# A change to a kernel

A Trainium2 kernel in raw Bass. Each change is traced through the code before it is run; then its result is given, and at the end why.

## The inputs

From the reference program:

~~~python
D_MODEL = 1024
BATCH = 1
SEQ = 512
DEPTH = 1
HEAD_DIM = 64
ATTN_HEADS = 8
ATTN_KV_HEADS = 2
ATTN_WIDTH = ATTN_HEADS * HEAD_DIM
KV_WIDTH = ATTN_KV_HEADS * HEAD_DIM
WINDOW = 128
BLOCK = 128
RWKV_HEADS = 8
RWKV_WIDTH = RWKV_HEADS * HEAD_DIM
MIX_WIDTH = ATTN_WIDTH + RWKV_WIDTH
DECAY_LORA = 64
ICLR_LORA = 64
GATE_LORA = 128
ATTN_COLS = ATTN_WIDTH + 2 * KV_WIDTH
RWKV_COLS = 3 * RWKV_WIDTH + DECAY_LORA + ICLR_LORA + GATE_LORA
IN_COLS = ATTN_COLS + RWKV_COLS
PEER_HEADS = 8
PEER_NKEYS = 128
PEER_EXPERTS = PEER_NKEYS * PEER_NKEYS
PEER_QDIM = 256
PEER_HALF = PEER_QDIM // 2
PEER_TOPK = 16
PEER_CHUNK = 128
LN_EPS = 1e-5
GN_EPS = 64e-5
kernel_name = 'hymba_swa_sink_rwkv7_peer_deepnorm_adaln'
_drawn_inputs = setup_inputs
def setup_inputs(seed: int = 0) -> dict:
    key = jax.random.key(seed)
    ks = jax.random.split(key, 32)
    L, D = DEPTH, D_MODEL
    beta = (8.0 * DEPTH) ** -0.25
    nrm = lambda i, shape, sc: jax.random.normal(ks[i], shape, jnp.float32) * sc
    uni = lambda i, shape, lo, hi: jax.random.uniform(ks[i], shape, jnp.float32, lo, hi)
    return {
        'x': nrm(0, (BATCH, SEQ, D), 1.0),
        'c': nrm(1, (BATCH, D), 1.0),
        'ada_w': nrm(2, (L, D, 6 * D), 0.5 * D ** -0.5),
        'ada_b': nrm(3, (L, 6 * D), 0.02),
        'w_in': nrm(4, (L, D, IN_COLS), D ** -0.5),
        'attn_sink': nrm(5, (L, ATTN_HEADS), 1.0),
        'shift_mu': uni(6, (L, RWKV_COLS), 0.0, 1.0),
        'decay_w0': uni(7, (L, RWKV_WIDTH), -6.0, 1.0),
        'decay_w2': nrm(8, (L, DECAY_LORA, RWKV_WIDTH), 0.5 * DECAY_LORA ** -0.5),
        'iclr_a0': nrm(9, (L, RWKV_WIDTH), 0.5),
        'iclr_a2': nrm(10, (L, ICLR_LORA, RWKV_WIDTH), 0.5 * ICLR_LORA ** -0.5),
        'gate_g2': nrm(11, (L, GATE_LORA, RWKV_WIDTH), GATE_LORA ** -0.5),
        'k_k': 0.85 + nrm(12, (L, RWKV_WIDTH), 0.05),
        'k_a': 1.0 + nrm(13, (L, RWKV_WIDTH), 0.05),
        'r_k': nrm(14, (L, RWKV_HEADS, HEAD_DIM), 0.1),
        'lnx_g': 1.0 + nrm(15, (L, RWKV_WIDTH), 0.05),
        'lnx_b': nrm(16, (L, RWKV_WIDTH), 0.02),
        'w_out': nrm(17, (L, MIX_WIDTH, D), beta * MIX_WIDTH ** -0.5),
        'ln1_g': 1.0 + nrm(18, (L, D), 0.05),
        'ln1_b': nrm(19, (L, D), 0.02),
        'peer_wq': nrm(20, (L, D, PEER_HEADS * PEER_QDIM), D ** -0.5),
        'peer_subkeys': nrm(21, (L, PEER_HEADS, 2, PEER_NKEYS, PEER_HALF), PEER_HALF ** -0.5),
        'peer_u': nrm(22, (L, PEER_EXPERTS, D), D ** -0.5),
        'peer_v': nrm(23, (L, PEER_EXPERTS, D), beta),
        'ln2_g': 1.0 + nrm(24, (L, D), 0.05),
        'ln2_b': nrm(25, (L, D), 0.02),
    }
def setup_inputs(seed=0):
    import zlib
    import numpy as np
    out = dict(_drawn_inputs(seed))
    spreads = {}
    factors = {'ada_b': 3.45,
     'attn_sink': 21.866,
     'decay_w2': 8.0,
     'iclr_a0': 3.979,
     'iclr_a2': 3.739,
     'k_k': 31.046,
     'k_a': 7.782,
     'r_k': 2.736,
     'lnx_g': 8.0,
     'lnx_b': 41.765,
     'ln2_b': 2.812}
    for name, (base, spread) in spreads.items():
        noise = np.random.default_rng([zlib.crc32(name.encode()), seed]).standard_normal(out[name].shape)
        drawn = base * np.exp(spread * noise) if base else spread * noise
        out[name] = __import__('jax').numpy.asarray(drawn.astype(out[name].dtype))
    for name, factor in factors.items():
        out[name] = (out[name] * factor).astype(out[name].dtype)
    return out
~~~

## The kernel

This version passes the check below. Parts that the changes do not touch are left out, as marked.

~~~python
import concourse.bass as bass
from concourse import mybir
from contextlib import ExitStack
import math
D = 1024
T = 512
P = 128
KD = D // P
NT = T // P
HD = 64
HEADS = 8
PAIRS = HEADS // 2
ATTN_COLS = 768
RW_TILES = 14
# ... lines 15 to 18 left out
START = 8
# ... lines 20 to 30 left out
R_C, R_ADAB, R_MU, R_W0, R_A0, R_KK, R_KA, R_RK, R_LXG, R_LXB = 0, 8, 56, 70, 74, 78, 82, 86, 90, 94
N_ROWS = 98
class Tally:
    def __init__(self, sem):
        self.sem, self.base, self.local, self.loop = sem, START, 0, None
    def value(self):
        turns = 0 if self.loop is None else self.loop[0] * self.loop[1]
        return turns + (self.base + self.local)
    def inc(self, ins):
        ins.then_inc(self.sem, 1)
        self.local += 1
        return ins
    def enter(self, i, per):
        self.base, self.local, self.loop = self.base + self.local, 0, (i, per)
    def leave(self, turns):
        assert self.local == self.loop[1], (self.local, self.loop[1])
        self.base, self.local, self.loop = self.base + turns * self.local, 0, None
def stepper(eng, tally):
    def step(ins):
        tally.inc(ins)
        eng.wait_ge(tally.sem, tally.value())
    return step
def hybrid_layer(nc, x, c, ada_w, ada_b, w_in, attn_sink, shift_mu, decay_w0, decay_w2, iclr_a0, iclr_a2,
# ... lines 54 to 56 left out
    with ctx:
        held, phase = [], [1]
        starters = (nc.sync, nc.scalar, nc.vector, nc.gpsimd, nc.tensor)
        def sem(name):
            held.append(nc.alloc_semaphore(f"{name}_{phase[0]}"))
            starters[len(held) % len(starters)].sem_inc(held[-1], START)
            return held[-1]
# ... lines 64 to 68 left out
        def keep(name, shape, dt=F32):
            return ctx.enter_context(nc.sbuf_tensor(name, shape, dt))
        bank = ctx.enter_context(nc.psum_tensor("bank", [P, 8 * 512], F32))
        banks = [bank[:, 512 * i:512 * i + 512] for i in range(8)]
        ident = keep("ident", [P, P])
        par = keep("par", [P, N_ROWS])
        mod = keep("mod", [P, 32])
        gt2 = keep("gt2", [P, D])
        wide = keep("wide", [P, KD, T])
        gt1 = keep("gt1", [P, D])
        x1_kept = nc.dram_tensor("x1_kept", [NT, P, D], F32, kind="Internal").ap()
        gates = nc.dram_tensor("gates", [P, T // TB, NKEYS, TB], F32, kind="Internal").ap()
        mix = ExitStack()
        mix.__enter__()
        def mk(name, shape, dt=F32):
            return mix.enter_context(nc.sbuf_tensor(name, shape, dt))
        diag2 = mk("diag2", [P, P])
        qT = mk("qT", [P, 4, T])
        kT = mk("kT", [P, 2, P + T])
        vtok = mk("vtok", [P, 1 + NT, P])
        PM = mk("PM", [P, RW_TILES, T])
# ... lines 90 to 92 left out
        AI = mk("AI", [P, PAIRS, T])
        GG = mk("GG", [P, PAIRS, T])
        KN = mk("KN", [P, PAIRS, T])
        BO = mk("BO", [P, PAIRS, T])
        PL = mk("PL", [P, PAIRS, T // CH])
# ... lines 98 to 102 left out
        hh = keep("hh", [P, KD, T], F32R)
        hl = keep("hl", [P, KD, T], F32R)
        ring = keep("ring", [P, 4 * AHEAD, T])
# ... lines 106 to 111 left out
        emit_experts(nc, bank, banks, sem, locals())
def emit_projections(nc, banks, sem, v):
    (x, c, ada_w, ada_b, w_in, shift_mu, decay_w0, decay_w2, iclr_a0, iclr_a2, gate_g2, k_k, k_a, r_k, lnx_g,
     lnx_b) = (v[n] for n in ("x", "c", "ada_w", "ada_b", "w_in", "shift_mu", "decay_w0", "decay_w2", "iclr_a0",
                              "iclr_a2", "gate_g2", "k_k", "k_a", "r_k", "lnx_g", "lnx_b"))
    (ident, par, mod, gt1, gt2, diag2, qT, kT, vtok, PM, SW, CS, AI, GG, KN, BO, PL) = (
        v[n] for n in ("ident", "par", "mod", "gt1", "gt2", "diag2", "qT", "kT", "vtok", "PM", "SW", "CS", "AI",
                       "GG", "KN", "BO", "PL"))
    ctx = ExitStack()
    with ctx:
        def sb(name, shape, dt=F32):
            return ctx.enter_context(nc.sbuf_tensor(name, shape, dt))
# ... lines 124 to 129 stand in the diff
        ada = [sb(f"ada{i}", [P, KD, 512]) for i in range(2)]
        wt = [sb(f"wt{i}", [P, KD, P]) for i in range(2)]
# ... lines 132 to 137 stand in the diff
        x_in = [sem(f"x_in{i}") for i in range(2)]
        ada_in = [sem(f"ada_in{i}") for i in range(2)]
        wt_in = [sem(f"wt_in{i}") for i in range(2)]
        gb_in = sem("gb_in")
        consts, rows_up, par_up, silu_up = sem("consts"), sem("rows_up"), sem("par_up"), sem("silu_up")
# ... lines 143 to 152 stand in the diff
        cs_scan, csm_up, exp_up, nk_up = sem("cs_scan"), sem("csm_up"), sem("exp_up"), sem("nk_up")
        wv = w_in.rearrange("o (k p) n -> p (o k) n", p=P)
        av = ada_w.rearrange("o (k p) n -> p (o k) n", p=P)
# ... lines 156 to 162 stand in the diff
        def _(sp):
            for name, src, n in (("c", c, 8), ("ada_b", ada_b, 48), ("mu", shift_mu, 14), ("w0", decay_w0, 4),
                                 ("a0", iclr_a0, 4), ("kk", k_k, 4), ("ka", k_a, 4), ("rk", r_k, 4),
                                 ("lxg", lnx_g, 4), ("lxb", lnx_b, 4)):
                at = {"c": R_C, "ada_b": R_ADAB, "mu": R_MU, "w0": R_W0, "a0": R_A0, "kk": R_KK, "ka": R_KA,
                      "rk": R_RK, "lxg": R_LXG, "lxb": R_LXB}[name]
                flat = src.rearrange("o h d -> (o h d)") if name == "rk" else src.rearrange("o n -> (o n)")
                sp.dma_start(rows[at:at + n, :], flat.rearrange("(n p) -> n p", p=P)).then_inc(rows_in, 16)
            for t in range(NT):
                if t >= 2:
                    sp.wait_ge(xt_up, START + 2 * (t - 1))
# ... lines 174 to 180 stand in the diff
            sp.dma_start(g2[:, :], gate_g2[0, :, :]).then_inc(lora_in, 16)
# ... lines 182 to 192 stand in the diff
                    sp.dma_start(wt[n][:, :, :], wv[:, :, bass.ds((i * 2 + n) * P, P)]).then_inc(wt_in[n], 16)
            for n in range(2):
                sp.wait_ge(proj_up, START + 17 + n)
                for d in range(2):
                    sp.dma_start(wt[n][:, :, 64 * d:64 * d + 64], wv[:, :, 512 + 64 * n:576 + 64 * n])\
# ... lines 198 to 209 stand in the diff
            step = stepper(pool, Tally(p_pool))
            step(pool.memset(ident[:, :], 0.0))
            pool.affine_select(out=ident[:, :], in_=ident[:, :], compare_op=ALU.not_equal, fill=1.0, base=0,
                               pattern=[[-1, P]], channel_multiplier=1).then_inc(consts, 1)
            step(pool.memset(diag2[:, :], 1.0))
            d2 = diag2[:, :].rearrange("p (b w) -> p b w", b=2)
            step(pool.affine_select(out=d2, in_=d2, compare_op=ALU.is_ge, fill=0.0, base=0,
                                    pattern=[[-CH, 2], [0, CH]], channel_multiplier=1))
            pool.affine_select(out=d2, in_=d2, compare_op=ALU.is_ge, fill=0.0, base=CH - 1,
                               pattern=[[CH, 2], [0, CH]], channel_multiplier=-1).then_inc(consts, 1)
            step(pool.memset(keepm[:, :], 1.0))
# ... lines 221 to 226 stand in the diff
                    pool.wait_ge(ss_up, START + p - 1)
                pool.tensor_tensor(tmp[p % 2][:, :], KN[:, p, :], KN[:, p, :], ALU.mult).then_inc(sq_up, 1)
            for p in range(PAIRS):
                pool.wait_ge(cs_scan, START + p + 1)
                pool.tensor_tensor(SW[:, p, :], CS[:, p, :], SW[:, p, :], ALU.subtract).then_inc(csm_up, 1)
            for p in range(PAIRS):
                pool.wait_ge(kp_up, START + PAIRS + p + 1)
                if p >= 2:
                    pool.wait_ge(bsum_up, START + p - 1)
                pool.tensor_tensor(tmp[2 + p % 2][:, :], PM[:, p, :], PM[:, 4 + p, :], ALU.mult).then_inc(rk_up, 1)
            for p in range(PAIRS):
                pool.wait_ge(exp_up, START + 3 * PAIRS)
                pool.wait_ge(nk_up, START + 2 * p + 2)
                pool.tensor_tensor(AI[:, p, :], AI[:, p, :], CS[:, p, :], ALU.mult).then_inc(p_pool, 1)
            for p in range(PAIRS):
                pool.wait_ge(rk_up, START + p + 1)
                pool.tensor_tensor(PM[:, 4 + p, :], PM[:, 4 + p, :], CS[:, p, :], ALU.mult).then_inc(p_pool, 1)
        @block.scalar
        def _(act):
            act.wait_ge(rows_up, START + 1)
            act.activation(par[:, :], banks[7][:, 0:N_ROWS], ACT.Copy).then_inc(par_up, 1)
            act.wait_ge(par_up, START + 1)
            act.activation(csT[:, :], par[:, R_C:R_C + KD], ACT.Sigmoid).then_inc(silu_up, 1)
# ... lines 250 to 256 left out
            for n in range(2):
                act.wait_ge(proj_up, START + n + 1)
                act.activation(PM[:, 12 + n, :], banks[n][:, :], ACT.Copy, scale=omu[:, 12 + n:13 + n])\
                    .then_inc(proj_scaled, 1)
            act.wait_ge(proj_mixed, START + 2)
            act.activation(PM[0:64, 12, :], PM[0:64, 12, :], ACT.Tanh).then_inc(lora_act, 1)
            act.activation(PM[:, 13, :], PM[:, 13, :], ACT.Sigmoid).then_inc(lora_act, 1)
            for p in range(PAIRS):
                for j, (dst, row) in enumerate(((SW, R_W0), (AI, R_A0), (GG, None))):
# ... lines 266 to 268 left out
                    if row is None:
                        act.activation(dst[:, p, :], src, ACT.Copy).then_inc(z_used, 1)
                    else:
                        act.activation(dst[:, p, :], src, ACT.Sigmoid, bias=par[:, row + p:row + p + 1])\
                            .then_inc(z_used, 1)
            with act.Fori(0, 6) as i:
                for n in range(2):
                    act.wait_ge(proj_up, START + 2 * i + (3 + n))
                    act.activation(PM[:, bass.ds(2 * i + n, 1), :].rearrange("p o t -> p (o t)"), banks[n][:, :],
                                   ACT.Copy, scale=omu[:, bass.ds(2 * i + n, 1)]).then_inc(proj_scaled, 1)
            with act.Fori(0, 2) as i:
                for n in range(2):
                    act.wait_ge(proj_up, START + 2 * i + (15 + n))
                    act.activation(qT[:, bass.ds(2 * i + n, 1), :].rearrange("p o t -> p (o t)"), banks[n][:, :],
                                   ACT.Copy, scale=HD ** -0.5).then_inc(proj_scaled, 1)
            for n in range(2):
                act.wait_ge(proj_up, START + 19 + n)
                act.activation(kT[:, n, P:], banks[n][:, :], ACT.Copy).then_inc(proj_scaled, 1)
            act.wait_ge(proj_up, START + 21)
            act.activation(vtok[:, 1:, :], banks[0][:, :].rearrange("p (t n) -> p t n", t=NT), ACT.Copy)\
                .then_inc(proj_scaled, 1)
# ... lines 290 to 300 left out
        def _(pe):
            pe.wait_ge(rows_in, START + 160)
            pe.wait_ge(consts, START + 1)
            pe.transpose(banks[7][:, 0:N_ROWS], rows[0:N_ROWS, :], ident[0:N_ROWS, 0:N_ROWS]).then_inc(rows_up, 1)
            for t in range(NT):
                pe.wait_ge(x_in[t % 2], START + 16 * (t // 2 + 1))
                for h in range(2):
                    n = 2 * t + h
                    if n >= 4:
                        pe.wait_ge(xt_used, START + n - 3)
                    for k in range(4):
                        last = pe.transpose(banks[2 + n % 4][:, k * P:(k + 1) * P],
# ... lines 313 to 327 stand in the diff
                    last = pe.matmul(banks[slot][:, :], wt[slot][:, k, :], hT[:, k, :], start=(k == 0),
                                     stop=(k == KD - 1))
                last.then_inc(proj_up, 1)
            for n in range(2):
                pe.wait_ge(wt_in[n], START + 16)
                project(n, n)
            pe.wait_ge(lora_in, START + 48)
            pe.wait_ge(lora_act, START + 2)
            for p in range(PAIRS):
                for j in range(3):
                    n = 3 * p + j
                    if n >= 2:
                        pe.wait_ge(z_used, START + n - 1)
                    cols = slice(p * P, (p + 1) * P)
# ... lines 342 to 352 stand in the diff
                    pe.wait_ge(proj_scaled, START + 2 * i + (13 + n))
                    pe.wait_ge(proj_mixed, START + 14)
                    project(n, None)
            for p in range(PAIRS):
                if p == 0:
                    pe.wait_ge(consts, START + 5)
                pe.wait_ge(sq_up, START + p + 1)
                if p >= 2:
                    pe.wait_ge(ss_max, START + p - 1)
                pe.matmul(banks[4 + p % 2][:, :], diag2[:, :], tmp[p % 2][:, :], start=True, stop=True)\
                    .then_inc(ss_up, 1)
            for n in range(2):
                pe.wait_ge(wt_in[n], START + 16 * 9 + 32)
                pe.wait_ge(proj_scaled, START + 17 + n)
                project(n, None)
            pe.wait_ge(wt_in[0], START + 16 * 9 + 48)
            pe.wait_ge(proj_scaled, START + 19)
            for t in range(NT):
                for k in range(KD):
# ... lines 372 to 377 stand in the diff
                if p >= 2:
# ... lines 379 to 395 stand in the diff
        @block.vector
        def _(dve):
            tally = Tally(p_dve)
            step = stepper(dve, tally)
            dve.wait_ge(par_up, START + 1)
            dve.wait_ge(silu_up, START + 1)
            dve.tensor_tensor(csT[:, :], csT[:, :], par[:, R_C:R_C + KD], ALU.mult).then_inc(silu_up, 1)
            dve.tensor_scalar(omu[:, :], par[:, R_MU:R_MU + RW_TILES], -1.0, 1.0, ALU.mult, ALU.add)\
# ... lines 404 to 409 stand in the diff
            dve.wait_ge(cols_used, START + 1)
            step(dve.tensor_scalar(mod[:, 8:16], mod[:, 8:16], 1.0, None, ALU.add))
            dve.wait_ge(xt_used, START + 8)
            for k in range(KD):
                dve.tensor_scalar(hT[:, k, :], hT[:, k, :], mod[:, 8 + k:9 + k], mod[:, k:k + 1],
                                  ALU.mult, ALU.add).then_inc(h_up, 1)
            for n in range(2):
                dve.wait_ge(proj_scaled, START + n + 1)
# ... lines 418 to 430 stand in the diff
            for p in range(PAIRS):
                dve.tensor_scalar(KN[:, p, :], PM[:, 4 + p, :], par[:, R_KK + p:R_KK + p + 1], None, ALU.mult)\
                    .then_inc(kp_up, 1)
            for p in range(PAIRS):
                dve.tensor_tensor_scan(out=CS[:, p, :], data0=keepm[:, :], data1=SW[:, p, :], initial=0.0,
                                       op0=ALU.mult, op1=ALU.add).then_inc(cs_scan, 1)
            for p in range(PAIRS):
                step(dve.tensor_scalar(BO[:, p, :], AI[:, p, :], -1.0, par[:, R_KA + p:R_KA + p + 1], ALU.add,
                                       ALU.mult))
                dve.scalar_tensor_tensor(out=PM[:, 4 + p, :], in0=BO[:, p, :], scalar=1.0, in1=PM[:, 4 + p, :],
                                         op0=ALU.add, op1=ALU.mult).then_inc(kp_up, 1)
# ... lines 442 to 452 left out
            for p in range(PAIRS):
                dve.wait_ge(rk_up, START + p + 1)
                dve.tensor_scalar(tmp[2 + p % 2][:, :], tmp[2 + p % 2][:, :], par[:, R_RK + p:R_RK + p + 1], None,
                                  ALU.mult).then_inc(rks_up, 1)
            for p in range(PAIRS):
                dve.wait_ge(bsum_up, START + p + 1)
                dve.tensor_tensor(BO[:, p, :], banks[4 + p % 2][:, :], PM[:, 8 + p, :], ALU.mult).then_inc(bo_up, 1)
            dve.wait_ge(exp_up, START + 2 * PAIRS)
            dve.tensor_copy(PL[:, :, :], PD[:, :, CH - 1::CH])
            dve.wait_ge(rk_up, START + PAIRS)
            dve.wait_ge(nk_up, START + 2 * PAIRS)
            for p in range(PAIRS):
                dve.tensor_tensor(PM[:, p, :], PM[:, p, :], PD[:, p, :], ALU.mult)
# ... lines 466 to 480 stand in the diff
        v[n] for n in ("ident", "par", "diag2", "qT", "kT", "vtok", "PM", "AI", "GG", "KN", "BO", "PL", "yT"))
    ctx = ExitStack()
    with ctx:
        def sb(name, shape, dt=F32):
            return ctx.enter_context(nc.sbuf_tensor(name, shape, dt))
        LV = 6
        masks = sb("masks", [P, 2, P])
        lvl = sb("lvl", [P, LV, P])
        window = sb("window", [P, 2, 2 * P])
# ... lines 490 to 518 left out
        p_dve, p_act, p_pool = sem("mix_dve"), sem("mix_act"), sem("mix_pool")
# ... lines 520 to 527 left out
        def cols(n):
            return bass.ds(n * P, P)
# ... lines 530 to 532 left out
        def _(sp):
            sp.dma_start(sinks[:, :], attn_sink.rearrange("o n -> (o n)").partition_broadcast(P))\
# ... lines 535 to 537 left out
        def _(pool):
            step = stepper(pool, Tally(p_pool))
# ... lines 540 to 564 left out
            with pool.Fori(0, NT) as n:
                now, before = waits(pool, n)
                before("tr", 4)
                pool.tensor_copy(Vs[:, :, :], PM[:, 8:12, cols(n)]).then_inc(ev["vs"], 1)
                decay = PL[:, :, bass.ds(2 * n, 2)].unsqueeze(3).broadcast_to([P, 4, 2, CH])
                for src, dst in ((AI[:, :, cols(n)], BHs), (PM[:, 4:8, cols(n)], KHs)):
                    pool.tensor_tensor(dst[:, :, :].rearrange("p a (c w) -> p a c w", c=2),
# ... lines 572 to 586 left out
                for c in range(2):
                    pool.tensor_tensor(dPL[:, c, :, :], ident[:, :].unsqueeze(1).broadcast_to([P, 4, P]),
                                       PL[:, :, bass.ds(2 * n + c, 1)].broadcast_to([P, 4, P]), ALU.mult)\
                        .then_inc(ev["dpl"], 1)
        @block.scalar
        def _(act):
            with act.Fori(0, NT) as n:
# ... lines 594 to 597 left out
                act.activation(AR[:, 1, :, :], PM[:, 0:4, cols(n)], ACT.Copy).then_inc(ev["ar"], 1)
                before("sc", 4)
                act.activation(qs[:, :, :], qT[:, :, cols(n)], ACT.Copy).then_inc(ev["qks"], 1)
                act.activation(ks[:, :, :], kT[:, :, bass.ds(n * P, 2 * P)], ACT.Copy).then_inc(ev["qks"], 1)
# ... lines 602 to 608 left out
                for j, (dst, name) in enumerate(((BH, "trB"), (KH, "trK"))):
                    now("tr", 3 + j, 4)
                    for c in range(2):
                        act.activation(dst[:, c, :, :], four(banks[6 + j][:, :]), ACT.Copy,
# ... lines 613 to 652 left out
        def _(pe):
            pe.wait_ge(ev["ready"], START + 1)
            with pe.Fori(0, NT) as n:
# ... lines 656 to 789 left out
                for h in range(HEADS):
                    now("ptc", h // 2 + 1, 4)
                    for k in range(2):
                        last = pe.matmul(banks[6][:, h * HD:(h + 1) * HD], PT[:, h, k, :],
                                         vtok[:, bass.ds(n + k, 1), 64 * (h // 4):64 * (h // 4) + 64]
# ... lines 795 to 801 left out
        def _(dve):
            per = 12
            chain = Tally(p_dve)
            dve.wait_ge(ev["ready"], START + 1)
            dve.wait_ge(ev["sink_in"], START + 16)
            with dve.Fori(0, NT) as n:
                now, before = waits(dve, n)
                chain.enter(n, per)
                step = stepper(dve, chain)
                before("gramK", 4)
                dve.tensor_copy(Bs[:, :, :], AI[:, :, cols(n)]).then_inc(ev["bks"], 1)
                dve.tensor_copy(Ks[:, :, :], PM[:, 4:8, cols(n)]).then_inc(ev["bks"], 1)
                def mask(bank, dst, name, g, e):
                    dve.tensor_tensor(dst[:, 4 * g + e:4 * g + e + 3:2, :, :].rearrange("p h u t -> p h (u t)"),
                                      banks[bank][:, :].rearrange("p (h u) -> p h u", h=2),
# ... lines 817 to 823 left out
                for g in range(2):
# ... lines 825 to 828 left out
                    dve.tensor_tensor(DT[g][:, :, :], DT[g][:, :, :],
                                      ident[:, :].unsqueeze(1).broadcast_to([P, 4, P]), ALU.add)\
# ... lines 831 to 835 left out
                for l in range(1, LV):
                    for g in range(2):
                        now("xx", 2 * (l - 1) + g + 1, 10)
                        dve.tensor_tensor(XX[g][:, :, :], four(banks[g][:, :]),
                                          ident[:, :].unsqueeze(1).broadcast_to([P, 4, P]), ALU.add)\
                            .then_inc(ev["xxc"], 1)
                now("qt")
                dve.tensor_tensor(QT[:, :, :], four(banks[5][:, :]), AR[:, 1, :, :], ALU.add)\
                    .then_inc(ev["qtc"], 1)
                dg = diag2[:, :].unsqueeze(1).broadcast_to([P, 4, P])
                for c in range(2):
# ... lines 847 to 849 left out
                    dve.tensor_tensor(GT[:, c, :, :], GT[:, c, :, :], dPL[:, c, :, :], ALU.add)\
# ... lines 851 to 854 left out
                for c in range(2):
# ... lines 856 to 859 left out
                    dve.tensor_tensor(S[1 - c][:, :, :], four(banks[c][:, :]), HS[:, c, :, :], ALU.add)\
# ... lines 861 to 865 left out
                dve.tensor_scalar(Yv[:, :, :], four(banks[5][:, :]), GN_EPS, None, ALU.add).then_inc(ev["vac"], 1)
                for g in range(2):
                    for e in range(2):
                        now("sc", 2 * g + e + 1, 4)
                        b = (2, 3, 6, 7)[2 * g + e]
                        last = dve.tensor_tensor(
                            SC[:, 4 * g + e:4 * g + e + 3:2, :], banks[b][:, :].rearrange("p (h k) -> p h k", h=2),
                            window[:, bass.ds((n + 3) // 4, 1), :].broadcast_to([P, 2, 2 * P]), ALU.add)
# ... lines 874 to 880 left out
                lx = [par[:, r:r + 4].unsqueeze(2).broadcast_to([P, 4, P]) for r in (R_LXG, R_LXB)]
# ... lines 882 to 884 left out
                step(dve.tensor_tensor(Yc[:, :, :], Yc[:, :, :], lx[1], ALU.add))
                step(dve.tensor_tensor(Yc[:, :, :], Yc[:, :, :], BO[:, :, cols(n)], ALU.add))
# ... lines 887 to 889 left out
                step(dve.tensor_tensor(rs[:, :], rs[:, :], es[:, :], ALU.add))
# ... lines 891 to 898 left out
                chain.leave(NT)
TB = 32
class Norm:
# ... lines 902 to 906 left out
    def moments(self, dve, step, t, tile):
# ... lines 908 to 910 left out
        step(dve.bn_aggr(out=self.mv[t % 2][:, :], in_=self.stats[t % 2][:, :, :].rearrange("p a b -> p (a b)")))
        return dve.tensor_scalar(self.sd[t % 2][:, :], self.mv[t % 2][:, 1:2], LN_EPS, None, ALU.add)
# ... lines 913 to 917 left out
def emit_mix_out(nc, banks, sem, v):
    x, w_out, ln1_g, ln1_b, ident, mod, gt1, yT, x1_kept, h2, hh, hl = (
        v[n] for n in ("x", "w_out", "ln1_g", "ln1_b", "ident", "mod", "gt1", "yT", "x1_kept", "h2", "hh", "hl"))
    ctx = ExitStack()
    with ctx:
        def sb(name, shape, dt=F32):
            return ctx.enter_context(nc.sbuf_tensor(name, shape, dt))
        wo = [sb(f"wo{k}", [P, D]) for k in range(KD)]
        xs = sb("xs", [P, NT, D])
        x1 = sb("x1", [P, NT, D])
        lg, lb = sb("lg", [P, D]), sb("lb", [P, D])
        norm = Norm(nc, sb, "n1_")
        wo_in = [sem(f"wo_in{k}") for k in range(KD)]
# ... lines 931 to 933 left out
        xt_up, h_up, hh_up, hl_up = sem("x1t_up"), sem("h2_up"), sem("hh_up"), sem("hl_up")
        p_dve, kept = sem("p_dve3"), sem("x1_kept3")
# ... lines 936 to 938 left out
        def _(sp):
            wv = w_out[0].rearrange("(k p) n -> k p n", p=P)
            for k in range(KD):
                sp.dma_start(wo[k][:, :], wv[k]).then_inc(wo_in[k], 16)
            sp.dma_start(xs[:, :, :], x[0].rearrange("(t p) d -> p t d", p=P)).then_inc(xs_in, 16)
            for dst, src in ((lg, ln1_g), (lb, ln1_b)):
                sp.dma_start(dst[:, :], src.rearrange("o n -> (o n)").partition_broadcast(P)).then_inc(ln_in, 16)
# ... lines 946 to 951 left out
        def _(pe):
# ... lines 953 to 959 left out
            for t in range(NT):
                if t >= 2:
                    pe.wait_ge(y_used, START + 2 * (t - 1))
                for h in range(2):
                    for k in range(KD):
                        if t == 0 and h == 0:
                            pe.wait_ge(wo_in[k], START + 16)
                        last = pe.matmul(banks[2 * (t % 2) + h][:, :], yT[:, k, t * P:(t + 1) * P],
                                         wo[k][:, 512 * h:512 * h + 512], start=(k == 0), stop=(k == KD - 1))
                    last.then_inc(y_up, 1)
                if t >= 1:
                    if t >= 3:
                        pe.wait_ge(h_up, START + 8 * (t - 2))
                    turn(t - 1)
            pe.wait_ge(h_up, START + 8 * (NT - 2))
            turn(NT - 1)
        def split(dve, t):
            cols = slice(t * P, (t + 1) * P)
            dve.wait_ge(h_up, START + 8 * (t + 1))
# ... lines 979 to 983 left out
        def _(dve):
            step = stepper(dve, Tally(p_dve))
            def head(t):
                for h in range(2):
                    half = slice(512 * h, 512 * h + 512)
                    dve.wait_ge(y_up, START + 2 * t + h + 1)
                    ins = dve.tensor_tensor(x1[:, t, half], banks[2 * (t % 2) + h][:, :], gt1[:, half], ALU.mult)
                    ins.then_inc(y_used, 1)
                dve.wait_ge(xs_in, START + 16)
                dve.wait_ge(y_used, START + 2 * t + 2)
                step(dve.scalar_tensor_tensor(out=x1[:, t, :], in0=xs[:, t, :], scalar=ALPHA, in1=x1[:, t, :],
                                              op0=ALU.mult, op1=ALU.add))
                norm.moments(dve, step, t, x1[:, t, :]).then_inc(var_up, 1)
            def tail(t):
# ... lines 998 to 1000 left out
                dve.tensor_tensor(x1[:, t, :], x1[:, t, :], lb[:, :], ALU.add).then_inc(x1_up, 1)
# ... lines 1002 to 1015 left out
        def _(act):
            for t in range(NT):
                act.wait_ge(var_up, START + t + 1)
                norm.root(act, t).then_inc(root_up, 1)
                for k in range(KD):
                    act.wait_ge(xt_up, START + 2 * t + k // 4 + 1)
                    act.activation(h2[:, k, t * P:(t + 1) * P],
                                   banks[4 + 2 * (t % 2) + k // 4][:, (k % 4) * P:(k % 4 + 1) * P], ACT.Identity,
                                   bias=mod[:, 16 + k:17 + k], scale=mod[:, 24 + k:25 + k]).then_inc(h_up, 1)
class ExpertScores:
    def __init__(self, nc, sb, sem, prefix, banks, ident, hh, hl, ring, peer_u):
        self.nc, self.banks, self.ident, self.hh, self.hl, self.ring = nc, banks, ident, hh, hl, ring
        self.u = [sb(f"{prefix}u{s}", [P, D]) for s in range(4)]
        self.uraw = sb(prefix + "uraw", [P, KD, P])
        self.uh = [sb(f"{prefix}uh{s}", [P, KD, P], F32R) for s in range(2)]
        self.ul = [sb(f"{prefix}ul{s}", [P, KD, P], F32R) for s in range(2)]
# ... lines 1032 to 1045 left out
    def product(self, pe, i, s, part=None):
        bank, uh, ul = self.banks[s % 2], self.uh[s % 2], self.ul[s % 2]
# ... lines 1048 to 1050 left out
        steps = [(uh, k, self.hh) for k in range(KD)] + [(uh, k, self.hl) for k in range(KD)]
        steps = [x for pair in zip(steps[:KD], steps[KD:]) for x in pair] + [(ul, k, self.hh) for k in range(KD)]
        for n in range(3 * KD) if part is None else range(3 * part, 3 * part + 3):
            if n == 2 * KD:
                pe.wait_ge(self.ul_up, START + 4 * i + s + 1)
            u, k, h = steps[n]
            last = pe.matmul(bank[:, :], u[:, k, :], h[:, k, :], start=(n == 0), stop=(n == 3 * KD - 1))
        if part in (None, KD - 1):
# ... lines 1059 to 1080 left out
def emit_routing(nc, banks, sem, v):
# ... lines 1082 to 1084 left out
    with ctx:
        def sb(name, shape, dt=F32):
            return ctx.enter_context(nc.sbuf_tensor(name, shape, dt))
        FV, IS, JS = (sb(n, [P, NT, HEADS, TOPK]) for n in ("FV", "IS", "JS"))
        wq = [sb(f"wq{c}", [P, KD, P]) for c in range(2)]
        sk = [sb(f"sk{c}", [P, P]) for c in range(2)]
        skT = [sb(f"skT{c}", [P, P]) for c in range(2)]
        q2 = [sb(f"q2{c}", [P, T]) for c in range(2)]
# ... lines 1093 to 1118 left out
        assert (AHEAD - HT) * 4 == T // TB
# ... lines 1120 to 1123 left out
        iota_up, p_dve = sem("iota_up"), sem("p_dve4")
# ... lines 1125 to 1127 left out
        def _(sp):
            wv = peer_wq[0].rearrange("(k p) n -> p k n", p=P)
            kv = peer_subkeys[0].rearrange("h c n d -> n (h c) d")
            for c in range(2):
                sp.dma_start(wq[c][:, :, :], wv[:, :, c * P:(c + 1) * P]).then_inc(wq_in[c], 16)
# ... lines 1133 to 1135 left out
            with sp.Fori(0, HT) as i:
                for s in range(4):
                    h, nxt = 4 * i + s, (4 * i + (s + 1)) % HEADS
                    for c in range(2):
                        sp.wait_ge(q_up, START + 2 * h + (c + 1))
                        sp.dma_start(wq[c][:, :, :], wv[:, :, bass.ds((2 * nxt + c) * P, P)]).then_inc(wq_in[c], 16)
                        sp.wait_ge(k_up, START + 2 * h + (c + 1))
                        sp.dma_start(sk[c][:, :], kv[:, bass.ds(2 * nxt + c, 1), :].rearrange("n o d -> n (o d)"))\
                            .then_inc(sk_in[c], 16)
                    sp.wait_ge(scores.turned, START + 8 * i + (2 * s + 2))
                    scores.load(sp, i + 1, s, bass.ds(4 * (i + 1) + s, 1))
            with sp.Fori(HT, AHEAD) as i:
                for s in range(4):
                    n = 4 * (i - HT) + s
                    sp.wait_ge(staged, START + (TB // 4) * (n + 1))
                    sp.dma_start(gates[:, bass.ds(n, 1), :, :].rearrange("p o j t -> p (o j t)"),
                                 stage[s % 2].rearrange("p j t -> p (j t)")).then_inc(sent[s % 2], 16)
                    sp.wait_ge(scores.turned, START + 8 * i + (2 * s + 2))
                    scores.load(sp, i + 1, s, bass.ds(4 * (i + 1) + s, 1))
            for b in range(2):
                sp.wait_ge(sent[b], START + 16 * (T // TB // 2))
# ... lines 1157 to 1161 left out
        def _(pool):
            pool.iota(iota[:, :], pattern=[[1, P]], base=0, channel_multiplier=0,
                      allow_small_or_imprecise_dtypes=True).then_inc(iota_up, 1)
            with pool.Fori(0, AHEAD) as i:
# ... lines 1166 to 1168 left out
        def _(pe):
            with pe.Fori(0, HT) as i:
                scores.turn(pe, i, 0)
                for s in range(4):
                    h = 4 * i + s
                    for c in range(2):
                        pe.wait_ge(wq_in[c], START + 16 * h + 16)
                        pe.wait_ge(q_out, START + 2 * h)
                        for k in range(KD):
                            last = pe.matmul(banks[4 + c][:, :], wq[c][:, k, :], h2[:, k, :], start=(k == 0),
                                             stop=(k == KD - 1))
# ... lines 1180 to 1204 left out
            with pe.Fori(HT, AHEAD) as i:
# ... lines 1206 to 1219 left out
        def _(act):
            with act.Fori(0, HT) as i:
# ... lines 1222 to 1255 left out
        def _(dve):
# ... lines 1257 to 1259 left out
            with dve.Fori(0, HEADS) as h:
# ... lines 1261 to 1287 left out
                flat = [[m[:, t, :, :].rearrange("p a b -> p (a b)") for t in range(NT)] for m in (cand, cand2)]
# ... lines 1289 to 1307 left out
            flat = tot[:, :, :].rearrange("p t h -> p (t h)")
# ... lines 1309 to 1332 left out
    for work, dst in ((cand, IS), (cand2, JS)):
        last = dve.tensor_reduce(dst[:, :, bass.ds(h, 1), :].rearrange("p t o k -> p t (o k)"),
                                 work[:, :, :, :], AX.X, ALU.add)
    step(last)
def emit_experts(nc, bank, banks, sem, v):
    peer_u, peer_v, ln2_g, ln2_b, ident, hh, hl, ring, gates, x1_kept, gt2, out = (
# ... lines 1339 to 1341 left out
    with ctx:
        def sb(name, shape, dt=F32):
            return ctx.enter_context(nc.sbuf_tensor(name, shape, dt))
        scores = ExpertScores(nc, sb, sem, "e_", banks, ident, hh, hl, ring, peer_u)
        vraw = [v["gt1"]] + [sb(f"vraw{s}", [P, D]) for s in range(1, 4)]
# ... lines 1347 to 1361 left out
        ln_in, var_up, root_up, centred, gained, x2_up, p_dve, p_y = (
# ... lines 1363 to 1369 left out
        def load_g(sp, q, turn):
            sp.dma_start(gt[q][:, :, :, :], gates[:, :, bass.ds(4 * turn + 2 * q, 2), :]).then_inc(g_in[q], 16)
        @block.sync
        def _(sp):
# ... lines 1374 to 1411 left out
            for dst, src in ((lg, ln2_g), (lb, ln2_b)):
                sp.dma_start(dst, src.rearrange("o n -> (o n)").partition_broadcast(P)).then_inc(ln_in, 16)
# ... lines 1414 to 1491 left out
        def _(pe):
            def unit(i, q, t):
# ... lines 1494 to 1499 left out
                for h in range(2):
                    b = banks[4 + 2 * (u % 2) + h]
                    half = slice(512 * h, 512 * h + 512)
# ... lines 1503 to 1520 left out
        def _(dve):
# ... lines 1522 to 1536 left out
            def turn(i):
                for q in range(2):
                    for t in range(NT):
# ... lines 1540 to 1543 left out
                        dve.tensor_tensor(acc[:, t, :], acc[:, t, :], b, ALU.add).then_inc(y_added, 1)
# ... lines 1545 to 1554 left out
            for t in range(NT):
# ... lines 1556 to 1563 left out
                dve.tensor_tensor(acc[:, t, :], acc[:, t, :], lb[:, :], ALU.add).then_inc(x2_up, 1)
# ... lines 1565 to 1581 left out
~~~

## The check

Each version is built for the chip and then run in the instruction-level simulator with its race detector on. The run must end, and the outputs must be finite and agree with the reference within bounds. A version can fail by a data race, a semaphore race, a deadlock, NaN or inf, wrong values, a read of memory that it has not written, or a refusal by the build. The simulator fills memory that was never written with NaN and refuses most reads of bytes that still belong to an earlier tile.

## Change 1, to the kernel above

~~~diff
--- before.py
+++ after.py
@@ -124,6 +124,7 @@
         rows = sb("rows", [P, P])
         csT = sb("csT", [P, KD])
         csw = sb("csw", [P, KD, P])
+        ones = sb("ones", [P, 1])
         omu = sb("omu", [P, RW_TILES])
         xin = [sb(f"xin{i}", [P, D]) for i in range(2)]
         hT = sb("hT", [P, KD, T])
@@ -132,6 +133,7 @@
         w2a2 = sb("w2a2", [P, 512])
         g2 = sb("g2", [P, 512])
         PD = sb("PD", [P, PAIRS, T])
+        asum = [sb(f"asum{i}", [P, 512]) for i in range(2)]
         keepm = sb("keepm", [P, T])
         tmp = [sb(f"tmp{i}", [P, T]) for i in range(4)]
         rows_in, lora_in = sem("rows_in"), sem("lora_in")
@@ -143,10 +145,10 @@
         cs_up = sem("cs_up")
         xt_up, xt_used = sem("xt_up"), sem("xt_used")
         cols_up, cols_used = sem("cols_up"), sem("cols_used")
-        ada_used, h_up = sem("ada_used"), sem("h_up")
+        ada_summed, ada_used, gates_up, h_up = sem("ada_summed"), sem("ada_used"), sem("gates_up"), sem("h_up")
         proj_up, proj_scaled, proj_mixed = sem("proj_up"), sem("proj_scaled"), sem("proj_mixed")
         lora_act, z_up, z_used = sem("lora_act"), sem("z_up"), sem("z_used")
-        p_dve, p_act, p_pool = sem("p_dve"), sem("p_act"), sem("p_pool")
+        p_dve, p_act, p_pool, p_sum = sem("p_dve"), sem("p_act"), sem("p_pool"), sem("p_sum")
         gate_up, gate_used = sem("gate_up"), sem("gate_used")
         sq_up, ss_up, ss_max, ss_root = sem("sq_up"), sem("ss_up"), sem("ss_max"), sem("ss_root")
         kp_up, rk_up, rks_up, bsum_up, bo_up = sem("kp_up"), sem("rk_up"), sem("rks_up"), sem("bsum_up"), sem("bo_up")
@@ -156,7 +158,7 @@
         xv = x.rearrange("o (t p) d -> p (o t) d", p=P)
         def ada_piece(m, half):
             return av[:, :, m * D + half * 512:m * D + half * 512 + 512]
-        pieces = [(m, half) for m in (0, 1, 2, 3, 4, 5) for half in (0, 1)]
+        pieces = [(m, half) for m in (0, 1, 3, 4, 2, 5) for half in (0, 1)]
         nc.all_engine_barrier()
         block = ctx.enter_context(nc.Block())
         @block.sync
@@ -174,7 +176,7 @@
                 sp.dma_start(xin[t % 2][:, :], xv[:, t, :]).then_inc(x_in[t % 2], 16)
             for n in range(4):
                 if n >= 2:
-                    sp.wait_ge(ada_used, START + n - 1)
+                    sp.wait_ge(ada_summed, START + n - 1)
                 sp.dma_start(ada[n % 2][:, :, :], ada_piece(*pieces[n])).then_inc(ada_in[n % 2], 16)
             sp.dma_start(w2a2[0:64, :], decay_w2[0, :, :]).then_inc(lora_in, 16)
             sp.dma_start(w2a2[64:128, :], iclr_a2[0, :, :]).then_inc(lora_in, 16)
@@ -182,11 +184,22 @@
             for n in range(2):
                 sp.dma_start(wt[n][:, :, :], wv[:, :, ATTN_COLS + (12 + n) * P:ATTN_COLS + (13 + n) * P])\
                     .then_inc(wt_in[n], 16)
-            with sp.Fori(0, 6) as i:
+            flat = ada_b.rearrange("o n -> (o n)")
+            for dst, m in ((gt1, 2), (gt2, 5)):
+                sp.dma_start(dst[:, :], flat[m * D:(m + 1) * D].partition_broadcast(P)).then_inc(gb_in, 16)
+            def weights(i, n):
+                sp.wait_ge(proj_up, START + 2 * i + (n + 1))
+                sp.dma_start(wt[n][:, :, :], wv[:, :, bass.ds((i * 2 + n) * P + ATTN_COLS, P)])\
+                    .then_inc(wt_in[n], 16)
+            with sp.Fori(0, 2) as i:
                 for n in range(2):
-                    sp.wait_ge(proj_up, START + 2 * i + (n + 1))
-                    sp.dma_start(wt[n][:, :, :], wv[:, :, bass.ds((i * 2 + n) * P + ATTN_COLS, P)])\
-                        .then_inc(wt_in[n], 16)
+                    weights(i, n)
+                    sp.wait_ge(ada_summed, START + 2 * i + (3 + n))
+                    sp.dma_start(ada[n][:, :, :], av[:, :, bass.ds((3 * D) + (2 * i + n) * 512, 512)])\
+                        .then_inc(ada_in[n], 16)
+            with sp.Fori(2, 6) as i:
+                for n in range(2):
+                    weights(i, n)
             with sp.Fori(0, 2) as i:
                 for n in range(2):
                     sp.wait_ge(proj_up, START + 2 * i + (13 + n))
@@ -198,12 +211,12 @@
                         .then_inc(wt_in[n], 16)
             sp.wait_ge(proj_up, START + 19)
             sp.dma_start(wt[0][:, :, :], wv[:, :, 640:768]).then_inc(wt_in[0], 16)
-            for n in range(4, 12):
-                sp.wait_ge(ada_used, START + n - 1)
+            for n in range(8, 12):
+                if n < 10:
+                    sp.wait_ge(ada_summed, START + n - 1)
+                else:
+                    sp.wait_ge(gates_up, START + n - 9)
                 sp.dma_start(ada[n % 2][:, :, :], ada_piece(*pieces[n])).then_inc(ada_in[n % 2], 16)
-            flat = ada_b.rearrange("o n -> (o n)")
-            for dst, m in ((gt1, 2), (gt2, 5)):
-                sp.dma_start(dst[:, :], flat[m * D:(m + 1) * D].partition_broadcast(P)).then_inc(gb_in, 16)
             sp.wait_ge(gb_in, START + 32)
         @block.gpsimd
         def _(pool):
@@ -221,6 +234,7 @@
             pool.memset(keepm[:, ::CH], 0.0).then_inc(consts, 1)
             pool.memset(kT[:, :, 0:P], 0.0).then_inc(consts, 1)
             pool.memset(vtok[:, 0, :], 0.0).then_inc(consts, 1)
+            pool.memset(ones[:, :], 1.0).then_inc(consts, 1)
             for p in range(PAIRS):
                 pool.wait_ge(kp_up, START + p + 1)
                 if p >= 2:
@@ -313,15 +327,16 @@
                                             xin[t % 2][:, (4 * h + k) * P:(4 * h + k + 1) * P], ident[:, :])
                     last.then_inc(xt_up, 1)
             pe.wait_ge(silu_up, START + 2)
-            def columns(n, col):
-                pe.wait_ge(ada_in[n % 2], START + 16 * (n // 2 + 1))
+            def columns(i, n):
+                pe.wait_ge(ada_summed, START + 2 * i + (n + 1))
                 for j in range(4):
-                    for k in range(KD):
-                        last = pe.matmul(banks[6][:, col + j:col + j + 1], ada[n % 2][:, k, j * P:(j + 1) * P],
-                                         csT[:, k:k + 1], start=(k == 0), stop=(k == KD - 1))
+                    last = pe.matmul(banks[6][:, bass.ds(8 * i + (4 * n + j), 1)], asum[n][:, j * P:(j + 1) * P],
+                                     ones[:, :], start=True, stop=True)
                 last.then_inc(ada_used, 1)
-            for n in range(4):
-                columns(n, 4 * n)
+            pe.wait_ge(consts, START + 6)
+            with pe.Fori(0, 2) as i:
+                for n in range(2):
+                    columns(i, n)
             pe.wait_ge(h_up, START + KD)
             def project(slot, w):
                 for k in range(KD):
@@ -342,11 +357,20 @@
                     w, r = ((w2a2[0:64, cols], PM[0:64, 12, :]), (w2a2[64:128, cols], PM[64:128, 12, :]),
                             (g2[:, cols], PM[:, 13, :]))[j]
                     pe.matmul(banks[2 + n % 2][:, :], w, r, start=True, stop=True).then_inc(z_up, 1)
-            with pe.Fori(0, 6) as i:
+            def rwkv_tile(i, n):
+                pe.wait_ge(wt_in[n], START + 16 * i + 32)
+                pe.wait_ge(proj_mixed, START + 2 * i + (n + 1))
+                project(n, None)
+            with pe.Fori(0, 2) as i:
                 for n in range(2):
-                    pe.wait_ge(wt_in[n], START + 16 * i + 32)
-                    pe.wait_ge(proj_mixed, START + 2 * i + (n + 1))
-                    project(n, None)
+                    rwkv_tile(i, n)
+            with pe.Fori(2, 4) as i:
+                for n in range(2):
+                    rwkv_tile(i, n)
+                    columns(i, n)
+            with pe.Fori(4, 6) as i:
+                for n in range(2):
+                    rwkv_tile(i, n)
             with pe.Fori(0, 2) as i:
                 for n in range(2):
                     pe.wait_ge(wt_in[n], START + 16 * i + 128)
@@ -372,6 +396,15 @@
                     last = pe.matmul(banks[0][:, t * P:(t + 1) * P], hT[:, k, t * P:(t + 1) * P], wt[0][:, k, :],
                                      start=(k == 0), stop=(k == KD - 1))
             last.then_inc(proj_up, 1)
+            def gate(n, bank):
+                pe.wait_ge(ada_in[n % 2], START + 16 * (n // 2 + 1))
+                for k in range(KD):
+                    last = pe.matmul(banks[bank][:, :], csw[:, k, :], ada[n % 2][:, k, :], start=(k == 0),
+                                     stop=(k == KD - 1))
+                last.then_inc(gates_up, 1)
+            pe.wait_ge(z_used, START + 12)
+            gate(8, 2)
+            gate(9, 3)
             for p in range(PAIRS):
                 pe.wait_ge(rks_up, START + p + 1)
                 pe.wait_ge(ss_max, START + PAIRS)
@@ -379,17 +412,6 @@
                     pe.wait_ge(bo_up, START + p - 1)
                 pe.matmul(banks[4 + p % 2][:, :], diag2[:, :], tmp[2 + p % 2][:, :], start=True, stop=True)\
                     .then_inc(bsum_up, 1)
-            def gate(n, bank):
-                pe.wait_ge(ada_in[n % 2], START + 16 * (n // 2 + 1))
-                for k in range(KD):
-                    last = pe.matmul(banks[bank][:, :], csw[:, k, :], ada[n % 2][:, k, :], start=(k == 0),
-                                     stop=(k == KD - 1))
-                last.then_inc(ada_used, 1)
-            pe.wait_ge(cols_used, START + 1)
-            gate(4, 2)
-            gate(5, 3)
-            for n in range(6, 10):
-                columns(n, 4 * n - 8)
             pe.wait_ge(gate_used, START + 2)
             gate(10, 2)
             gate(11, 3)
@@ -404,6 +426,26 @@
                 .then_inc(silu_up, 1)
             dve.wait_ge(silu_up, START + 3)
             step(dve.tensor_copy(csw[:, :, :], csT[:, :].unsqueeze(2).broadcast_to([P, KD, P])))
+            def summed(i, n, marks):
+                dve.wait_ge(ada_in[n], START + 16 * i + 16)
+                dve.wait_ge(ada_used, START + 2 * i + (n - 1))
+                for k in range(KD):
+                    if k == 0:
+                        ins = dve.tensor_scalar(asum[n][:, :], ada[n][:, k, :], csT[:, k:k + 1], None, ALU.mult)
+                    else:
+                        ins = dve.scalar_tensor_tensor(out=asum[n][:, :], in0=ada[n][:, k, :],
+                                                       scalar=csT[:, k:k + 1], in1=asum[n][:, :],
+                                                       op0=ALU.mult, op1=ALU.add)
+                    if k < KD - 1:
+                        marks(ins)
+                    else:
+                        ins.then_inc(ada_summed, 1)
+            marks = Tally(p_sum)
+            with dve.Fori(0, 2) as i:
+                marks.enter(i, 2 * (KD - 1))
+                for n in range(2):
+                    summed(i, n, stepper(dve, marks))
+                marks.leave(2)
             dve.wait_ge(ada_used, START + 4)
             dve.tensor_tensor(mod[:, 0:16], banks[6][:, 0:16], par[:, R_ADAB:R_ADAB + 16], ALU.add)\
                 .then_inc(cols_used, 1)
@@ -418,13 +460,24 @@
                 dve.scalar_tensor_tensor(out=PM[:, 12 + n, 1:], in0=banks[n][:, 0:T - 1],
                                          scalar=par[:, R_MU + 12 + n:R_MU + 13 + n], in1=PM[:, 12 + n, 1:],
                                          op0=ALU.mult, op1=ALU.add).then_inc(proj_mixed, 1)
-            with dve.Fori(0, 6) as i:
+            def mixed(i, n):
+                dve.wait_ge(proj_scaled, START + 2 * i + (3 + n))
+                pm = PM[:, bass.ds(2 * i + n, 1), 1:].rearrange("p o t -> p (o t)")
+                dve.scalar_tensor_tensor(out=pm, in0=banks[n][:, 0:T - 1],
+                                         scalar=par[:, bass.ds(2 * i + (R_MU + n), 1)], in1=pm,
+                                         op0=ALU.mult, op1=ALU.add).then_inc(proj_mixed, 1)
+            with dve.Fori(0, 2) as i:
                 for n in range(2):
-                    dve.wait_ge(proj_scaled, START + 2 * i + (3 + n))
-                    pm = PM[:, bass.ds(2 * i + n, 1), 1:].rearrange("p o t -> p (o t)")
-                    dve.scalar_tensor_tensor(out=pm, in0=banks[n][:, 0:T - 1],
-                                             scalar=par[:, bass.ds(2 * i + (R_MU + n), 1)], in1=pm,
-                                             op0=ALU.mult, op1=ALU.add).then_inc(proj_mixed, 1)
+                    mixed(i, n)
+            with dve.Fori(2, 4) as i:
+                marks.loop = (i - 2, 2 * (KD - 1))
+                for n in range(2):
+                    mixed(i, n)
+                    summed(i, n, stepper(dve, marks))
+                marks.leave(2)
+            with dve.Fori(4, 6) as i:
+                for n in range(2):
+                    mixed(i, n)
             dve.wait_ge(consts, START + 5)
             dve.wait_ge(z_used, START + 12)
             dve.wait_ge(proj_mixed, START + 14)
@@ -466,15 +519,13 @@
                 dve.tensor_tensor(KN[:, p, :], KN[:, p, :], SW[:, p, :], ALU.mult)
             dve.wait_ge(gb_in, START + 32)
             for m, gt in ((0, gt1), (1, gt2)):
-                dve.wait_ge(ada_used, START + (6 if m == 0 else 12))
+                dve.wait_ge(gates_up, START + 2 * m + 2)
                 for h in range(2):
                     dve.tensor_tensor(gt[:, h * 512:(h + 1) * 512], banks[2 + h][:, :], gt[:, h * 512:(h + 1) * 512],
                                       ALU.add).then_inc(gate_used, 1)
-                if m == 0:
-                    dve.wait_ge(ada_used, START + 10)
-                    step(dve.tensor_tensor(mod[:, 16:32], banks[6][:, 16:32],
-                                           par[:, R_ADAB + 24:R_ADAB + 40], ALU.add))
-                    dve.tensor_scalar(mod[:, 24:32], mod[:, 24:32], 1.0, None, ALU.add)
+            dve.wait_ge(ada_used, START + 8)
+            step(dve.tensor_tensor(mod[:, 16:32], banks[6][:, 16:32], par[:, R_ADAB + 24:R_ADAB + 40], ALU.add))
+            dve.tensor_scalar(mod[:, 24:32], mod[:, 24:32], 1.0, None, ALU.add)
 def emit_mixing(nc, banks, sem, v):
     attn_sink = v["attn_sink"]
     (ident, par, diag2, qT, kT, vtok, PM, AI, GG, KN, BO, PL, yT) = (
~~~

### Trace

1. The diff, in order.
 - Allocation: `ones` [P,1] and two `asum` tiles [P,512] in SBUF.
 - Semaphores `ada_summed`, `gates_up` and `p_sum` are new.
 - `pieces` is reordered so that m runs 0,1,3,4,2,5.
 - SP: the first four ada loads wait on `ada_summed`. The bias loads into `gt1`/`gt2` move up. The six-turn weight loop splits into `Fori(0, 2)`, with ada loads interleaved, and `Fori(2, 6)`. The late ada loads shrink to n=8..11.
 - Pool: memset of `ones`, a sixth `consts` increment.
 - PE: `columns(i, n)` multiplies `asum[n]` by `ones` into banks[6]. The tile loop splits 0-2, 2-4 (with columns), 4-6. `gate` moves before the bsum matmuls and increments `gates_up`.
 - DVE: new `summed`, run in a loop 0-2 before `mod` and again inside the mixed loop 2-4. The tail waits on `gates_up`, then on `ada_used`.

2. Space. The additions are 4096 + 4 bytes per partition. The definitions of `SW` and `CS` fall in left-out lines, and whether they are separate tiles or views of `wide` changes the sum by 16 KiB. The total cannot be formed, so it stays an open risk.

3. Are the new operands written and legal? `ones` is filled by `pool.memset(ones[:, :], 1.0).then_inc(consts, 1)`, the sixth increment after ident, diag2, keepm, kT and vtok. PE has `pe.wait_ge(consts, START + 6)` ahead of the first column. The older waits on START+1 and START+5 still name the same earlier memsets. The stationary operand is [128,128] from `asum`, the moving operand [128,1], and the output one fp32 PSUM column. Each column matmul has `start=True`, which by the Trainium skill's PSUM page clears written bits over the bank but not data, so the earlier columns keep their values. `csT` is complete before `summed`: DVE passes `dve.wait_ge(silu_up, START + 3)`. All inputs start at partition 0.

4. First DVE loop. `summed(0,0)` waits `ada_in[0]` at START+16 and `ada_used` at START-1, which is already met. `summed(0,1)` waits `ada_used` at START+0. `summed(1,0)` waits START+32 and `ada_used` START+1, meaning columns(0,0) has finished reading `asum[0]`. `summed(1,1)` waits `ada_used` START+2. Each reuse is covered. The dependent chain over k uses `marks`: 7 steps per piece, 14 per turn, so `marks.leave(2)` sees local 14 and sets the base to START+28. The second loop's `marks.loop = (i - 2, 14)` starts from that base with local 0. The tally holds.

5. Column indices: 8i + 4n + j gives 0..15 for i=0,1 and 16..31 for i=2,3, with m=3 at 16..23 and m=4 at 24..31. This matches `par[:, R_ADAB + 24:R_ADAB + 40]`. Could PE write banks[6] while DVE reads it for `mod[:, 0:16]`? PE waits `h_up` START+8 first, and DVE produces `h_up` only after waiting on `cols_used`. Ordered.

6. SP's interleaved loop. The lines are `weights(i, n)`, then `sp.wait_ge(ada_summed, START + 2 * i + (3 + n))`, then the load into `ada[n]`.
 - i=0, n=0: weight load after proj_up START+1, then `ada_summed` START+3. The first DVE loop supplies four increments in all, so it passes.
 - i=0, n=1: proj_up START+2, then `ada_summed` START+4. Passes.
 - i=1, n=0: proj_up START+3, weight load, then `ada_summed` START+5.
 - i=1, n=1: would need `ada_summed` START+6.
 The thresholds are right for buffer reuse: piece 6 overwrites piece 4 in `ada[0]`, so the fifth sum must be finished. Who supplies the fifth sum, and when?

7. The fifth increment comes from `summed(2, 0)` in `dve.Fori(2, 4)`. Ahead of it on DVE's in-order stream stand all of `dve.Fori(0, 2)` and then `mixed(2, 0)`. `mixed(1, 1)` waits `proj_scaled` START + 2 + 4 = START+6. `mixed(2, 0)` waits START+7. ACT supplies these after `act.wait_ge(proj_up, START + 2 * i + (3 + n))`: for i=1, n=1 that is proj_up START+6.

8. Where does proj_up 6 come from? project(0) and project(1) give 1 and 2. rwkv_tile(0,0), (0,1), (1,0), (1,1) give 3, 4, 5, 6. rwkv_tile(1,1) begins with `pe.wait_ge(wt_in[n], START + 16 * i + 32)`, so `wt_in[1]` must reach START+48. The increments on `wt_in[1]` are the initial tile (16), weights(0,1) (32) and weights(1,1) (48). weights(1,1) is the next item on SP after the ada load of turn i=1, n=0, which sits behind the wait for `ada_summed` START+5.

9. The cycle:
 - SP at (1,0) needs the fifth `ada_summed`.
 - DVE is in `mixed(1, 1)`, needing `proj_scaled` START+6.
 - ACT needs proj_up START+6.
 - PE is at rwkv_tile(1,1), needing `wt_in[1]` START+48.
 - SP would issue that load only after its own wait.
 Could another queue issue the load? The only printed writers of `wt` are SP's, and `weights` is called only in the two SP loops. Could `ada_summed` reach 5 by another route? Its only increment is the last k of `summed`, and the early loop gives exactly four. Even if weights(1,1) were already out, the fifth sum would need rwkv_tile(2,0), hence weights(2,0), which lies in `sp.Fori(2, 6)` after the blocked loop. So the cycle closes twice over and does not depend on timing.

10. Remaining places. Gates: `gate(8, 2)` waits `ada_in[0]` START+80, the fifth load (pieces 0,2,4,6,8), and z_used START+12 frees banks 2 and 3. Pieces 10 and 11 wait `gates_up` START+1 and +2. DVE reads after START+2 and START+6. PE issues only four gates: 8, 9, 10 and 11, which makes `gates_up` START+4. The DVE wait is `START + 2 * m + 2` with m taken from `((0, gt1), (1, gt2))`.

11. Correction to step 10: m is 0 and 1 there, so the thresholds are START+2 and START+4, and the four gates meet both. That tail holds, though the run never gets that far.

12. Weighing. The stop in step 9 is certain on every schedule, because each of the four waits is a plain threshold on an in-order stream. No race was found before it. The only thing that could come earlier is a space refusal, which rests on left-out allocations. The forecast is a hang, with SP at `ada_summed` START+5 and PE, ACT and DVE stalled behind the missing `wt[1]` load.

Verdict before the run: it deadlocks (chance of passing: 3 in 100).

### Result

The version deadlocked.

~~~text
DeadlockException: Deadlock detected!
simulate(): machine quiescent with 7 timeline(s) still parked — deadlock:
  Core 0: ACT waits for PE, PE waits for SP, SP waits for DVE, DVE waits for ACT.
  The program has branches, so an instruction said to be still to come may never run.
  Core 0: ACT is stuck at I-6810 (FusedRegOps, just before kernel.py:291): proj_up_1 (Sem122) is 13 and must be >= 14. PE I-661 (Matmult, kernel.py:343) adds 1 on each pass of its loop, and PE is stuck in that loop at I-664; 10 more instructions would add to it.
  Core 0: PE is stuck at I-664 (RegisterAlu, just before kernel.py:343): wt_in1_1 (Sem107) is 40 and must be >= 56. SP I-177 (DMACopy, kernel.py:192) adds 16 on each pass of its loop, and SP is stuck in that loop at I-6799; 4 more instructions would add to it.
  Core 0: SP is stuck at I-6799 (FusedRegOps, just before kernel.py:198): ada_summed_1 (Sem118) is 12 and must be >= 13. DVE I-1186 (TensorScalarPtr, kernel.py:436) would add 1, but comes 27 instructions after I-6844, where DVE is stuck; 1 more instruction would add to it.
  Core 0: DVE is stuck at I-6844 (FusedRegOps, just before kernel.py:466): proj_scaled_1 (Sem123) is 13 and must be >= 14. ACT I-405 (Activation, kernel.py:291) adds 1 on each pass of its loop, and ACT is stuck in that loop at I-6810; 6 more instructions would add to it.
  Core 0: PL is stuck at I-284 (TensorTensor, kernel.py:242): kp_up_1 (Sem138) is 8 and must be >= 9. DVE I-1292 (TensorScalarPtr, kernel.py:485) would add 1, but comes 63 instructions after I-6844, where DVE is stuck; 7 more instructions would add to it.
~~~

## Trying a fix

Step 9 found this ring. With START = 8, SP's 13 is `ada_summed` START+5, DVE's 14 is `proj_scaled` START+6, ACT's 14 is `proj_up` START+6, and PE's 56 is `wt_in[1]` START+48. The turn-1 wait belongs behind `weights(2, n)`.

~~~diff
--- before.py
+++ after.py
@@ -192,11 +192,13 @@
                 sp.dma_start(wt[n][:, :, :], wv[:, :, bass.ds((i * 2 + n) * P + ATTN_COLS, P)])\
                     .then_inc(wt_in[n], 16)
-            with sp.Fori(0, 2) as i:
+            for n in range(2):
+                weights(0, n)
+            with sp.Fori(1, 3) as i:
                 for n in range(2):
                     weights(i, n)
-                    sp.wait_ge(ada_summed, START + 2 * i + (3 + n))
-                    sp.dma_start(ada[n][:, :, :], av[:, :, bass.ds((3 * D) + (2 * i + n) * 512, 512)])\
+                    sp.wait_ge(ada_summed, START + 2 * i + (1 + n))
+                    sp.dma_start(ada[n][:, :, :], av[:, :, bass.ds((2 * D) + (2 * i + n) * 512, 512)])\
                         .then_inc(ada_in[n], 16)
-            with sp.Fori(2, 6) as i:
+            with sp.Fori(3, 6) as i:
                 for n in range(2):
                     weights(i, n)
~~~

Turn 1 loads pieces 4 and 5 after sums 3 and 4. Turn 2 waits for sums 5 and 6, each behind the `weights(2, n)` load its projection needs. Columns stay 3D to 5D, and `ada_in` still reaches START+64 for `summed(3, n)`. The space total is unchanged. The remaining risks are `weights(0, n)` passing a plain integer to `bass.ds`, and a race or wrong value in the tail that the hang concealed; a pass is likelier. Chance of passing: 85 in 100.

The patched version passed the check.

The pass confirms that the shifted loop breaks the ring and that plain integers in `weights(0, n)` build; the patched version was not run on a chip. The patch cures the fault: all four reuse thresholds, START+3 to START+6, stay, and only their turn moves. Given up is one turn of lead: pieces 4 to 7 are queued one turn later, behind two more weight loads. Pieces 4 and 5 were not in the ring; they move only because the loop is shifted whole. The interleaving is kept.

## Why change 1 failed

The rule, from code and message: a wait must not precede on its queue anything that the increment it waits for needs. Before the change, all twelve weight loads of `Fori(0, 6)` stood ahead of the ada loads from piece 4 on, so none was behind a wait for `ada_used` START+3 or later. The cycle uses semaphore thresholds alone, so a chip would hang too (not run); the Trainium skill's page "Debugging Trainium Hangs" names unsatisfiable waits as a usual cause.

The trace in hindsight. The trace's forecast was right, and steps 6 to 9 decided it. Steps 1 and 10 hold false words. Step 1: "the first four ada loads wait on `ada_summed`"; `if n >= 2` makes only loads 2 and 3 wait, at START+1 and START+2. Step 10: "DVE reads after START+2 and START+6"; with m = 0 and 1 the thresholds are START+2 and START+4, as step 11 corrected. Step 2 left the space total open because of left-out allocations; the result settles that the build had space. The patched version's pass bears out the tail that steps 10 and 11 traced but the hang never reached.

To carry over. When a wait is placed ahead of other work on one queue, as with a buffer-reuse wait interleaved into a load loop, follow the awaited increment back through every engine and check that it needs nothing issued later on that same queue. Recount this per trip: here trip (0,1) passes and trip (1,0) does not.
